# A change to a kernel

A Trainium2 kernel in Tile. Each change is traced through the code before it is run; then its result is given, and at the end why.

## The inputs

From the reference program:

~~~python
D_MODEL = 1024
BATCH = 1
SEQ = 256
DEPTH = 2
ATTN_WIDTH = D_MODEL // 2
ATTN_HEAD_DIM = 64
ATTN_HEADS = ATTN_WIDTH // ATTN_HEAD_DIM
MOBA_BLOCK = 256
MOBA_TOPK = 3
Q_CHUNK = 128
SSD_INNER = D_MODEL // 2
SSD_HEAD_DIM = 64
SSD_HEADS = SSD_INNER // SSD_HEAD_DIM
SSD_GROUPS = 2
SSD_STATE = 128
SSD_CONV = 4
SSD_CHUNK = 256
SSD_CONV_CH = SSD_INNER + 2 * SSD_GROUPS * SSD_STATE
IN_COLS = 3 * ATTN_WIDTH + SSD_INNER + SSD_CONV_CH + SSD_HEADS
MIX_WIDTH = ATTN_WIDTH + SSD_INNER
CONF_KERNEL = 31
FFN_HIDDEN = -(-8 * D_MODEL // (3 * 256)) * 256
N_EVEN = (DEPTH + 1) // 2
N_ODD = DEPTH // 2
DN_ALPHA = (2 * DEPTH) ** 0.25
DN_BETA = (8 * DEPTH) ** -0.25
LN_EPS = 1e-5
RMS_EPS = 1e-5
kernel_name = 'moba_mamba2_conformer_deepnorm_hybrid'
_first_inputs = setup_inputs
_narrow_inputs = setup_inputs
~~~

The reference program's inputs, by name, type and shape:

~~~text
x: float32 [1, 256, 1024]
mix_w_in: float32 [1, 1024, 3080]
ssd_conv_w: float32 [1, 4, 1024]
ssd_conv_b: float32 [1, 1024]
ssd_dt_bias: float32 [1, 8]
ssd_a_log: float32 [1, 8]
ssd_d: float32 [1, 8]
ssd_norm_w: float32 [1, 512]
mix_w_out: float32 [1, 1024, 1024]
conv_w_pw1: float32 [1, 1024, 2048]
conv_b_pw1: float32 [1, 2048]
conv_dw_w: float32 [1, 31, 1024]
conv_dw_b: float32 [1, 1024]
conv_ln_g: float32 [1, 1024]
conv_ln_b: float32 [1, 1024]
conv_w_pw2: float32 [1, 1024, 1024]
conv_b_pw2: float32 [1, 1024]
ffn_w_gate: float32 [2, 1024, 2816]
ffn_w_up: float32 [2, 1024, 2816]
ffn_w_down: float32 [2, 2816, 1024]
ln_mix_g: float32 [2, 1024]
ln_mix_b: float32 [2, 1024]
ln_ffn_g: float32 [2, 1024]
ln_ffn_b: float32 [2, 1024]
~~~

## The kernel

This version passes the check below. Parts that the changes do not touch are left out, as marked.

~~~python
from contextlib import ExitStack, contextmanager
import numpy as np
import concourse.bass as bass
import concourse.tile as tile
from concourse import mybir
from concourse.masks import make_identity
from concourse._compat import with_exitstack
F32 = mybir.dt.float32
F32R = mybir.dt.float32r
AF = mybir.ActivationFunctionType
ALU = mybir.AluOpType
AX = mybir.AxisListType
PSUM = bass.MemoryType.PSUM
P = 128
S = 256
D = 1024
KT = D // P
HID = 2816
NJ = HID // P
CONF = 31
PAD = CONF - 1
ALPHA = 4.0 ** 0.25
EPS = 1e-5
NEG = -1e30
C_CW, C_CB, C_DS, C_NW, C_BPW, C_DW, C_DB, C_LG, C_LB, C_DQ = (
    0, 32, 40, 44, 48, 64, 312, 320, 328, 336)
R_SSD, NSSD, R_LN, R_BP2 = 0, 16, 16, 16 + 8 * 1024
N_IN, N_OUT, N_FFN, N_PW1, N_PW2 = 12, 4, 33, 8, 4
NCHUNK = N_IN + N_OUT + 2 * N_FFN + N_PW1 + N_PW2
RING = 5
RAW = 3
NX = 3
FIRST = 2
WARM = 7
HALVES = [(0, 1024), (1024, 2048)]
START = [(0, 512), (512, 1024), (1024, 1536), (1536, 2048)]
QUADS = [5, 4, 4, 5, 4, 5, 5, 5]
POOL_T = [7, 7, 6, 7, 6, 3, 4, 3]
LAG = 4
HALVED = 1
HS_BUFS, HP_BUFS, AP_BUFS = 3, 7, 4
PATIENCE = dict(PE=0, ACT=200, DVE=150, GP=60, SP=200)
AHEAD = 400
NPRM = C_DQ + 4 * sum(QUADS)
class Pools:
    def __init__(self, tc):
        self.tc, self.ring, self.first, self.closed = tc, {}, {}, []
        self.live = {}
    @contextmanager
    def pool(self, name, bufs=1, **kw):
        with self.tc.tile_pool(name=name, bufs=bufs, **kw) as p:
            yield Pool(self, p, name, bufs)
        self.closed += self.live.pop(name, [])
class Pool:
    def __init__(self, rec, pool, name, bufs):
        self.rec, self.pool, self.name, self.bufs = rec, pool, name, bufs
        self.after = list(rec.closed)
    def tile(self, shape, dtype, name, tag=None, bufs=None):
        kw = {k: v for k, v in (("tag", tag), ("bufs", bufs)) if v is not None}
        t = self.pool.tile(shape, dtype, name=name, **kw)
        n = t.tensor.name
        self.rec.ring[n] = ((self.name, tag or n), bufs or self.bufs, self.after)
        self.rec.live.setdefault(self.name, []).append(n)
        return t
def issue_order(tc, nc, pools):
    PE, ACT, DVE, GP, SP = (getattr(mybir.EngineType, n)
                            for n in ("PE", "Activation", "DVE", "Pool", "SP"))
    trace = nc.cur_bb.bb.instructions
    fixed = ("TilePoolBoundary", "TileManualSchedule")
    ins = [i for i in trace if str(i.opcode) not in fixed]
    def aps(xs):
        out = []
        for a in xs:
            b = getattr(a, "bass_ap", None)
            if b is not None:
                out.append(b)
        return out
    def region(b):
# ... lines 79 to 83 left out
        for s, n in reversed(ap[1:]):
            m = 0
            if s == 0:
                continue
            for k in range(n):
                m |= mask << (k * s)
            mask = m
        return t.name, p0, p0 + ap[0][1], mask << f0
    def in_dram(b):
        return pools.ring.get(b.tensor.name, ((None, None),))[0][0] == "dram"
    def free(b):
        n = 1
        for s, c in list(b.ap)[1:]:
            n *= c
        return n
    def in_psum(b):
        return pools.ring.get(b.tensor.name, ((None, None),))[0][0] in ("pacc", "pgu", "pms")
    def cost(i):
        o, r = aps(i.outs), aps(i.ins)
        op = str(i.opcode)
        if "Register" in op:
            return 50
        n = max([free(b) for b in o] + [free(b) for b in r if i.engine in (DVE,)])
        if i.engine == PE:
            if o and o[0].ap[0][1] < P and region(o[0])[1] > 0:
# ... lines 109 to 117 left out
        if i.engine == DVE:
# ... lines 119 to 121 left out
            return n * 1.042 + 69 + 61 * ptr
        if i.engine == GP:
            if op != "TensorTensor":
                return 1.04 * n + 60 if op != "TensorScalarPtr" else 260 + 3.33 * n if n > 4 else 180
            return 2.1 * n + 149 + (370 if n < 8 else 0)
        return 600
    eng = [i.engine for i in ins]
    cst = [cost(i) for i in ins]
    N = len(ins)
    deps = [dict() for _ in range(N)]
    acc = {}
    users = {}
    rings = {}
    dma_n = [0] * N
    for k, i in enumerate(ins):
        w = aps(i.outs)
        r = aps(i.ins)
        for b, wr in [(b, False) for b in r] + [(b, True) for b in w]:
            nm = b.tensor.name
            if nm not in pools.ring:
                dma_n[k] = max(dma_n[k], free(b) * b.ap[0][1])
                continue
            if eng[k] == SP:
                dma_n[k] = max(dma_n[k], free(b) * b.ap[0][1])
            p0, p1, m = (0, 128, 1) if in_psum(b) or in_dram(b) else region(b)[1:]
            if nm not in acc:
                acc[nm] = []
                key, bufs, after = pools.ring[nm]
                rings.setdefault(key, []).append(nm)
                for a in after:
                    for u in users.get(a, ()):
                        deps[k][u] = 1
            elif users[nm][0] != k:
                deps[k].setdefault(users[nm][0], 0)
            keep = []
            for e in acc[nm]:
                j, ewr, q0, q1, em = e
                hit = j != k and p0 < q1 and q0 < p1 and (em & m)
                same = eng[j] == PE and eng[k] == PE and wr and ewr and j != k
                if (wr or ewr) and (hit or same):
                    deps[k][j] = 1
                if not (wr and hit and p0 <= q0 and q1 <= p1 and em & ~m == 0):
                    keep.append(e)
            keep.append((k, wr, p0, p1, m))
            acc[nm] = keep
            users.setdefault(nm, []).append(k)
    for e in (GP, DVE):
        mine, mv = [], None
        for k, i in enumerate(ins):
            if eng[k] != e:
                continue
            if "Register" in str(i.opcode):
                for j in mine:
                    deps[k][j] = 1
                mv = k
            elif mv is not None:
                deps[k][mv] = 1
            mine.append(k)
    before = []
    for k in range(N):
        if eng[k] == PE:
            before.append(k)
        elif eng[k] == SP and len(before) > AHEAD:
            deps[k].setdefault(before[-1 - AHEAD], 0)
    last, group, prev = None, [], []
    func = [None] * N
    NAME = {PE: "PE", ACT: "ACT", DVE: "DVE", GP: "GP", SP: "SP"}
    for k, i in enumerate(ins):
        if eng[k] != ACT:
            continue
        f = str(getattr(i, "func", "")).split(".")[-1]
        if f not in ("Silu", "Exp", "Sigmoid"):
            continue
        func[k] = f
        if f != last:
            prev, group, last = group, [], f
        for j in prev:
            deps[k][j] = 0
        group.append(k)
    users = {t: sorted(set(u)) for t, u in users.items()}
    LAT = {PE: 205, ACT: 140, DVE: 145, GP: 95, SP: 900}
    PAIR = {(PE, PE): 0, (PE, GP): 290, (ACT, PE): 160, (ACT, GP): 182, (DVE, DVE): 118,
            (DVE, GP): 173, (GP, GP): 130}
    def lat(j, k):
        return PAIR.get((eng[j], eng[k]), LAT[eng[j]])
    succ = [[] for _ in range(N)]
    for k in range(N):
        for j in deps[k]:
            succ[j].append(k)
    dur = [max(c, d * 4 / 360.0) if eng[k] == SP else c for k, (c, d) in enumerate(zip(cst, dma_n))]
    tail = [0.0] * N
    heirs = [[] for _ in range(N)]
    for ts in rings.values():
        for a, b in zip(ts, ts[pools.ring[ts[0]][1]:]):
            for k in users[a]:
                if k < users[b][0]:
                    heirs[k].append(users[b][0])
    nxt = None
    for k in reversed(range(N)):
# ... lines 221 to 223 left out
        for s in heirs[k]:
            t = max(t, tail[s] + LAT[eng[k]])
        if eng[k] == PE:
            if nxt is not None:
                t = max(t, tail[nxt])
# ... lines 229 to 231 left out
    ring_pos, ring_live = {}, {}
    tile_left = {t: len(u) for t, u in users.items()}
    tiles_of = [[] for _ in range(N)]
    for t, u in users.items():
# ... lines 236 to 262 left out
    def slot_time(k):
        t0 = 0.0
        for t in tiles_of[k]:
            if users[t][0] == k:
                key = pools.ring[t][0]
                if rings[key][ring_pos[key]] != t or not frees[key]:
                    return None
                t0 = max(t0, min(frees[key]))
        return t0
    done = 0
    while done < N:
# ... lines 274 to 304 left out
        else:
# ... lines 306 to 312 left out
            elif e == GP:
                ov = max(0.0, min(st + d, dve[1]) - max(st, dve[0]))
                if ov > 0:
                    clock[DVE] += 0.5 * ov if d > 600 else 0
                    d = max(d + 0.1 * ov, dve[1] + 100 - st if d < 600 else 0)
                gp_from = st
            end = clock[e] = st + d
        order[e].append(k)
        done += 1
        for t in tiles_of[k]:
            key = pools.ring[t][0]
            if users[t][0] == k:
                frees[key].remove(min(frees[key]))
# ... lines 326 to 329 left out
        for s in succ[k]:
            left[s] -= 1
            avail[s] = max(avail[s], end + lat(k, s) if deps[s][k] else st)
            if left[s] == 0:
                ready[eng[s]].append(s)
    where = {}
    for k in sorted(range(N), key=lambda k: (start[k], k)):
        where[k] = len(where)
    seq = sorted(range(N), key=lambda k: where[k])
    pool_of = {}
    for t in users:
        pool_of.setdefault(pools.ring[t][0][0], []).append(min(where[k] for k in users[t]))
    marks = []
    later = [i for i in trace if str(i.opcode) in fixed]
    at = N
    for i in reversed(later):
        if str(i.opcode) == "TilePoolBoundary" and "op=alloc" in str(i):
            name = str(i).split("pool=")[1].split()[0]
            at = min([at] + pool_of.get(name, []))
        if "Begin" in str(i):
# ... lines 350 to 352 left out
    new, m = [], 0
    for n, k in enumerate(seq):
        while m < len(marks) and marks[m][0] <= n:
            new.append(marks[m][1])
            m += 1
        new.append(ins[k])
    new += [x[1] for x in marks[m:]]
    assert len(new) == len(trace)
    trace[:] = new
    return {ins[k].name: (start[k], dur[k]) for k in range(N)}
class Flow:
    def __init__(self, nc, pool, w):
        self.nc, self.pool, self.w = nc, pool, w
        self.raw, self.parts = [], []
        self.steps = 0
        self.todo = [(i, c) for i in range(NCHUNK) for c in (START if i == 0 else HALVES)]
        self.pos = 0
        self.done = 0
        self.tasks = []
        self.ready = set()
    def load(self, c=(0, 2048)):
        if c[0] == 0:
            i = len(self.raw)
            self.raw.append(self.pool.tile([P, 2048], F32, name=f"wr{i}", tag="wr", bufs=RAW))
        self.nc.sync.dma_start(self.raw[-1][:, slice(*c)], self.w[len(self.raw) - 1][:, slice(*c)])
    def split(self):
        nc = self.nc
        i, c = self.todo[self.steps]
        self.steps += 1
        if c[0] == 0:
            while len(self.raw) < min(i + RAW, NCHUNK):
                self.load()
            self.parts.append(
                (self.pool.tile([P, 2048], F32R, name=f"wh{i}", tag="wh", bufs=RING),
                 self.pool.tile([P, 2048], F32R, name=f"wl{i}", tag="wl", bufs=RING)))
        sl = slice(*c)
        hi, lo = self.parts[i]
        nc.scalar.activation(hi[:, sl], self.raw[i][:, sl], AF.Copy)
        nc.vector.tensor_sub(lo[:, sl], self.raw[i][:, sl], hi[:, sl])
    def may_split(self):
        return self.steps < len(self.todo) and self.todo[self.steps][0] < self.done + RING
    def next(self):
        i = self.pos
        self.pos += 1
        while self.steps < len(self.todo) and self.todo[self.steps][0] <= i:
            self.split()
        return self.parts[i]
    def free(self, n=1):
        self.done += n
    def add(self, gen, delay=0):
        self.tasks.append([gen, delay])
    def step(self):
        for t in list(self.tasks):
            if t[1] > 0:
                t[1] -= 1
                continue
            try:
                next(t[0])
            except StopIteration:
                self.tasks.remove(t)
    def tick(self):
        if self.may_split():
            self.split()
        self.step()
    def drain(self):
        while self.tasks:
            self.step()
    def until(self, *names):
        while not set(names) <= self.ready:
            self.step()
@with_exitstack
def trunk(ctx: ExitStack, tc: tile.TileContext, pools, w, prm, rows, x, xt, out):
    nc = tc.nc
    act, vec, pe, pool = nc.scalar, nc.vector, nc.tensor, nc.gpsimd
    cp = ctx.enter_context(pools.pool(name="cp", bufs=1))
    wp = ctx.enter_context(pools.pool(name="wp", bufs=1))
    pacc = ctx.enter_context(pools.pool(name="pacc", bufs=4, space=PSUM))
    pgu = ctx.enter_context(pools.pool(name="pgu", bufs=2, space=PSUM))
    pms = ctx.enter_context(pools.pool(name="pms", bufs=2, space=PSUM))
    dram = ctx.enter_context(pools.pool(name="dram", bufs=3, space=bass.MemoryType.DRAM))
    flow = Flow(nc, wp, w)
    tick = flow.tick
    def acc_bank(name):
        return pacc.tile([P, 512], F32, name=name, tag="acc")
    def acc4(n):
        return [[acc_bank(f"{n}{t}{f}") for f in range(2)] for t in range(2)]
    def misc(name):
        return pms.tile([P, 512], F32, name=name, tag="misc")
    def gu(name):
        return pgu.tile([P, 512], F32, name=name, tag="gu")
    def mm3(o, lh, ll, rh, rl, start, stop):
        pe.matmul(o, lh, rh, start=start, stop=False)
        pe.matmul(o, lh, rl, start=False, stop=False)
        pe.matmul(o, ll, rh, start=False, stop=stop)
    def half(t):
        return slice(t * P, (t + 1) * P)
    def cols(f):
        return slice(f * 512, (f + 1) * 512)
    xh = cp.tile([P, KT, S], F32R, name="xh")
    xl = cp.tile([P, KT, S], F32R, name="xl")
    xtok = cp.tile([P, 2, D], F32, name="xtok")
    prmt = cp.tile([P, C_DQ], F32, name="prmt")
    ident = cp.tile([P, P], F32, name="ident")
    make_identity(nc, ident)
    id4 = cp.tile([P, 32], F32, name="id4")
# ... lines 458 to 461 left out
    mhalf = cp.tile([P, 4], F32, name="mhalf")
    pool.memset(mhalf, -0.5)
    def rsqrt(dst, src, scale, n):
        t = cp.tile([P, n], F32, name="rs", tag=f"rs{n}", bufs=4)
        if scale == 1.0:
            pool.tensor_scalar(t, src, EPS, None, op0=ALU.add)
        else:
            pool.tensor_scalar(t, src, scale, EPS, op0=ALU.mult, op1=ALU.add)
        pool.tensor_tensor(dst, t, mhalf[:, :n], ALU.pow)
    spare = cp.tile([P, 1], F32, name="spare")
    def table(func):
        act.activation(spare, mhalf[:, :1], func)
    def ln_rows(i):
        t = cp.tile([P, 2, D], F32, name=f"gb{i}", tag="lngb")
        nc.sync.dma_start(t, rows[R_LN + i * 2 * D:R_LN + (i + 1) * 2 * D]
                          .rearrange("(a d) -> a d", a=2).partition_broadcast(P))
        return t
    class Norm:
        def __init__(self, n, acc, gb):
            self.n, self.acc, self.gb = n, acc, gb
            self.st = [cp.tile([P, 2, 6], F32, name=f"st{n}{t}", tag=f"st{t}") for t in range(2)]
            self.mv = [cp.tile([P, 2], F32, name=f"mv{n}{t}", tag=f"mv{t}") for t in range(2)]
            self.rstd = [cp.tile([P, 1], F32, name=f"rd{n}{t}", tag=f"rd{t}") for t in range(2)]
        def sum(self, t, f):
            r = xtok[:, t, cols(f)]
            vec.scalar_tensor_tensor(r, r, ALPHA, self.acc[t][f], op0=ALU.mult, op1=ALU.add)
            vec.bn_stats(self.st[t][:, f, :], r)
        def stat(self, t):
            vec.bn_aggr(self.mv[t], self.st[t])
            rsqrt(self.rstd[t], self.mv[t][:, 1:2], 1.0, 1)
            for f in range(2):
                r = xtok[:, t, cols(f)]
                vec.scalar_tensor_tensor(r, r, self.mv[t][:, 0:1], self.gb[:, 0, cols(f)],
                                         op0=ALU.subtract, op1=ALU.mult)
        def fin(self, t, f, aside=False):
            r, b = xtok[:, t, cols(f)], self.gb[:, 1, cols(f)]
            if aside:
                act.activation(r, r, AF.Copy, scale=self.rstd[t])
                pool.tensor_add(r, r, b)
            else:
                vec.scalar_tensor_tensor(r, r, self.rstd[t], b, op0=ALU.mult, op1=ALU.add)
        def flip(self, t, f):
            ps = misc(f"lt{self.n}{t}{f}")
            for i in range(4):
                pe.transpose(ps[:, half(i)], xtok[:, t, half(4 * f + i)], ident)
            src = ps.rearrange("p (i t) -> p i t", i=4)
            hi, lo = [v[:, 4 * f:4 * f + 4, half(t)] for v in (xh, xl)]
            act.activation(hi, src, AF.Copy)
            return lambda: vec.tensor_sub(lo, src, hi)
# ... lines 511 to 544 left out
        def middle():
            l0 = nm.flip(1, 0)
            l1 = nm.flip(1, 1)
            l0()
            l1()
        head(middle)
    def wstat(name, bank=gu):
        hi, lo = flow.next()
        o = bank(name).rearrange("p (c t) -> p c t", c=2)
        for c in range(2):
            for k in range(KT):
                sl = slice(k * 256 + c * P, k * 256 + (c + 1) * P)
                mm3(o[:, c, :], hi[:, sl], lo[:, sl], xh[:, k, :], xl[:, k, :],
                    k == 0, k == KT - 1)
                if k % 4 == 3:
                    if c == 1 and k == KT - 1:
                        flow.free()
                    tick()
        return o
# ... lines 564 to 583 left out
    def tail_of(acc, ch, ops):
        def tail(t, f, parts=None):
            for n in range(len(ch)) if parts is None else parts:
                hi, lo = ch[n]
                for j, (lh, ll) in enumerate(ops[n]):
                    sl = slice(j * 1024 + f * 512, j * 1024 + f * 512 + 512)
                    mm3(acc[t][f], lh[:, half(t)], ll[:, half(t)], hi[:, sl], lo[:, sl],
                        False, n == len(ch) - 1 and j == 1)
                if t == 1 and f == 1:
                    flow.free()
                tick()
        tail.n = len(ch)
        return tail
    def xstat_out(acc, ops, start):
        hi, lo = flow.next()
        for j, (lh, ll) in enumerate(ops):
            for t in range(2):
                for f in range(2):
                    sl = slice(j * 1024 + f * 512, j * 1024 + f * 512 + 512)
                    mm3(acc[t][f], lh[:, half(t)], ll[:, half(t)], hi[:, sl], lo[:, sl],
                        start and j == 0, False)
                if j == 1 and t == 1:
                    flow.free()
                tick()
    class Ffn:
        def __init__(self, n):
            self.n, self.h = n, {}
        def head(self, scope, middle):
            self.st, self.fp = scope
            by_halves(f"fh{self.n}", self.evac)(middle)
        def tiles(self, j):
            self.h[j] = tuple(self.fp.tile([P, S], F32R, name=f"{a}{self.n}_{j}", tag=a, bufs=7)
                              for a in ("hh", "hl"))
            return self.h[j]
        def evac(self, i, t, o):
            if t == 0:
                self.tiles(i)
            hh, hl = self.h[i]
            sg = self.fp.tile([P, P], F32, name="sgt", tag="sgt", bufs=3)
            act.activation(sg, o[:, :P], AF.Silu)
            vec.tensor_mul(sg, sg, o[:, P:])
            yield
            ps = misc(f"ht{i}{t}")
            pe.transpose(ps[:, :P], sg, ident)
            act.activation(hh[:, half(t)], ps[:, :P], AF.Copy)
            vec.tensor_sub(hl[:, half(t)], ps[:, :P], hh[:, half(t)])
        def side(self, j, o):
            hh, hl = self.tiles(j)
            sg = self.fp.tile([P, S], F32, name="sg", tag="sg", bufs=3)
            h = self.fp.tile([P, S], F32, name="h", tag="h", bufs=3)
            act.activation(sg, o[:, 0, :], AF.Silu)
            yield
            vec.tensor_mul(h, sg, o[:, 1, :])
            act.activation(hh, h, AF.Copy)
            vec.tensor_sub(hl, h, hh)
        def run(self):
            nd = NJ // 2
            acc = None
            for j in range(NX, NJ):
                o = wstat(f"f{self.n}_{j}")
                flow.add(self.side(j, o))
                if j % 2 == 1 and j < NJ - 1:
                    d = (j - 3) // 2
                    if acc is None:
                        acc = acc4(f"fa{self.n}")
                    xstat_out(acc, [self.h[2 * d + i] for i in range(2)], d == 0)
            flow.drain()
            ch = [flow.next() for _ in range(2)]
            tail = tail_of(acc, ch, [[self.h[2 * d + i] for i in range(2)]
                                     for d in (nd - 2, nd - 1)])
            return acc, tail
    l0 = ExitStack()
    lp = l0.enter_context(pools.pool(name="l0", bufs=1))
    def tk(name, dt=F32):
        return lp.tile([P, S], dt, name=name, tag="tk", bufs=20)
    xtr = xtok.rearrange("p t (k s) -> p (t k) s", s=S)
    wdt = lp.tile([P, 64], F32, name="wdt")
    rowt = lp.tile([P, NSSD], F32, name="rowt")
    xt3 = xt.rearrange("(k p) t -> p k t", p=P)
    for a, b in START:
        ks = slice(a // 256, b // 256)
        nc.sync.dma_start(xtr[:, ks, :], xt3[:, ks, :])
        flow.load((a, b))
    nc.sync.dma_start(prmt[:, :C_BPW], prm[:, :C_BPW])
    for c in HALVES:
        flow.load(c)
    nc.sync.dma_start(wdt, prm[:, NPRM:NPRM + 64])
    nc.sync.dma_start(prmt[:, C_BPW:], prm[:, C_BPW:C_DQ])
    wdp = lp.tile([P, KT, 32], F32, name="wdp")
    pool.memset(wdp, 0.0)
    pool.tensor_copy(wdp[:, :, :8], wdt.rearrange("p (k h) -> p k h", k=KT))
    warm = lp.tile([P, P], F32, name="warm")
    vec.memset(warm, 1.0)
    pw = misc("warm")
    for n in range(WARM):
        pe.matmul(pw[:, :P], warm, warm, start=True, stop=True)
    def first(name):
        o = [acc_bank(f"{name}{c}")[:, :S] for c in range(2)]
        for k in range(KT):
            for a, b in START if flow.pos == 0 else HALVES:
                if a != 256 * k:
                    continue
                if flow.pos == 0:
                    ks = slice(k, b // 256)
                    act.activation(xh[:, ks, :], xtr[:, ks, :], AF.Copy)
                    vec.tensor_sub(xl[:, ks, :], xtr[:, ks, :], xh[:, ks, :])
                flow.split()
            hi, lo = flow.parts[flow.pos]
            for c in range(2):
                sl = slice(k * 256 + c * P, k * 256 + (c + 1) * P)
                mm3(o[c], hi[:, sl], lo[:, sl], xh[:, k, :], xl[:, k, :], k == 0, k == KT - 1)
        flow.pos += 1
        flow.free()
        return o
    nc.sync.dma_start(rowt, rows[R_SSD:R_SSD + NSSD].partition_broadcast(P))
    dtb, alog = rowt[:, 0:8], rowt[:, 8:16]
    tri = lp.tile([P, 384], F32, name="tri")
    pool.memset(tri, 1.0)
    for c in (0, 256):
        pool.affine_select(tri[:, c:c + P], tri[:, c:c + P], pattern=[[1, P]],
                           compare_op=ALU.is_ge, fill=0.0, base=0, channel_multiplier=-1)
    dist = lp.tile([P, 384], F32, name="dist")
    for c, b in ((0, 0), (128, -128), (256, 0)):
        pool.iota(dist[:, c:c + P], pattern=[[1, P]], base=b, channel_multiplier=-1,
                  allow_small_or_imprecise_dtypes=True)
        if c != 128:
            pool.affine_select(dist[:, c:c + P], dist[:, c:c + P], pattern=[[-1, P]],
                               compare_op=ALU.is_ge, fill=NEG, base=0, channel_multiplier=1)
    sel = lp.tile([P, 8], F32R, name="sel")
    pool.tensor_copy(sel, id4[:, :8])
    qs = lp.tile([P, 8], F32, name="qs")
    pool.memset(qs, 0.0)
    for h in range(8):
        pool.memset(qs[(h % 2) * 64:(h % 2) * 64 + 64, h:h + 1], 0.125 * 2.0 ** (h + 1))
    xbc, ready = {}, flow.ready
    def conv4(o, tiles):
        a = [lp.tile([P, S], F32, name=f"ca{c}", tag="ca", bufs=4) for c in tiles]
        cw = [prmt[:, C_CW + 4 * c:C_CW + 4 * c + 4] for c in tiles]
        for i, c in enumerate(tiles):
            act.activation(a[i], o[i], AF.Identity, scale=cw[i][:, 3:4],
                           bias=prmt[:, C_CB + c:C_CB + c + 1])
# ... lines 725 to 731 left out
        yield
        for i, c in enumerate(tiles):
            xbc[c] = tk(f"xbc{c}")
            act.activation(xbc[c], a[i], AF.Silu)
            ready.add(c)
    u, dt, e, rr, r2, ser = [lp.tile([P, 2, 8], F32, name=n) for n in
                             ("u", "dt", "e", "rr", "r2", "ser")]
    nadt = lp.tile([P, 2, 4, 32], F32, name="nadt")
    pool.memset(nadt, 0.0)
    aexp = lp.tile([P, 8], F32, name="aexp")
    acs = lp.tile([P, 16], F32, name="acs")
    pd = lp.tile([P, S], F32, name="pd")
    ct = lp.tile([P, S], F32R, name="ct")
    cbm = lp.tile([P, 2, 384], F32, name="cbm")
    xdt = lp.tile([P, 2, 8, 64], F32, name="xdt")
    ys = [lp.tile([P, S], F32, name=f"y{c}") for c in range(4)]
    tri0, ones = tri[:, 0:P], tri[:, P:2 * P]
    def ssd():
        ps = misc("pd")
        for r in range(2):
            for j in range(4):
                pe.matmul(ps[32 * j:32 * j + 32, :S], wdp[:, 4 * r + j, :], xtr[:, 4 * r + j, :],
                          start=r == 0, stop=r == 1, tile_position=(0, 32 * j))
        act.activation(pd, ps[:, :S], AF.Copy)
        yield
        pdt = misc("pdt")
        for t in range(2):
            pe.matmul(pdt[:, t * 8:t * 8 + 8], pd[:, half(t)], id4[:, :8], start=True, stop=True)
        vec.tensor_add(u, pdt[:, :16].rearrange("p (t h) -> p t h", t=2),
                       dtb[:, None, :].to_broadcast([P, 2, 8]))
        vec.tensor_scalar(e, u, -1.0, None, op0=ALU.mult)
        vec.tensor_tensor(e, e, u, ALU.min)
        while not {4, 5, 6, 7} <= ready:
            yield
        for g in range(2):
            pcb = misc(f"pcb{g}")
            pe.matmul(pcb[:, 0:256], xbc[4 + g][:, 0:P], xbc[6 + g], start=True, stop=True)
            pe.matmul(pcb[:, 256:384], xbc[4 + g][:, P:], xbc[6 + g][:, P:], start=True, stop=True)
            vec.tensor_mul(cbm[:, g, :], pcb[:, :384], tri)
            yield
# ... lines 772 to 776 left out
        vec.tensor_scalar(rr, e, 2.0, None, op0=ALU.add)
# ... lines 778 to 787 left out
        vec.scalar_tensor_tensor(ser, ser, 2.0, rr, op0=ALU.add, op1=ALU.mult)
        vec.scalar_tensor_tensor(dt, u, 0.0, ser, op0=ALU.max, op1=ALU.add)
# ... lines 790 to 793 left out
        nt = [nadt[:, t, 0, :8] for t in range(2)]
        pe.matmul(pcs[:, 0:8], tri0, nt[0], start=True, stop=True)
        pe.matmul(pcs[:, 8:16], ones, nt[0], start=True, stop=False)
        pe.matmul(pcs[:, 8:16], tri0, nt[1], start=False, stop=True)
        vec.tensor_scalar(acs, pcs[:, :16], -1.0, None, op0=ALU.mult)
        pct = misc("pct")[:, :S]
        nt = [nadt[:, t].rearrange("p a h -> p (a h)") for t in range(2)]
        pe.matmul(pct[:, 0:P], nt[0], tri0, start=True, stop=True)
        pe.matmul(pct[:, P:S], nt[0], ones, start=True, stop=False)
        pe.matmul(pct[:, P:S], nt[1], tri0, start=False, stop=True)
        act.activation(ct, pct, AF.Copy)
        vec.tensor_sub(ct[32:64, :], pct[32:64, :], ct[32:64, :])
        yield
        for t in range(2):
            px = misc(f"px{t}")
            for c in range(4):
                pe.transpose(px[:, half(c)], xbc[c][:, half(t)], ident)
            px3 = px.rearrange("p (h d) -> p h d", h=8)
            vec.tensor_mul(xdt[:, t], px3, dt[:, t, :][:, :, None].to_broadcast([P, 8, 64]))
            yield
        ems = {}
        def decay(h):
            pb = misc(f"pb{h}")
            pe.matmul(pb[:, :S], sel[:, h:h + 1].to_broadcast([P, P]), ct, start=True, stop=True)
            em = lp.tile([P, 384], F32, name=f"em{h}", tag="em", bufs=4)
            act.activation(em[:, 0:256], pb[:, 0:256], AF.Relu, bias=acs[:, h:h + 1])
            act.activation(em[:, 256:384], pb[:, P:256], AF.Relu, bias=acs[:, 8 + h:9 + h])
            act.activation(em, em, AF.Exp, scale=-1.0)
            vec.tensor_mul(em, em, cbm[:, h // 4, :])
            ems[h] = em
        def apply(c):
            py = acc_bank(f"py{c}")
            side2(py, lambda s, h: xdt[:, s, h, :], ems, c)
            vec.scalar_tensor_tensor(ys[c], xbc[c], prmt[:, C_DS + c:C_DS + c + 1], py[:, :S],
                                     op0=ALU.mult, op1=ALU.add)
# ... lines 829 to 837 left out
    def qk_evac(o, n, query):
        for c in range(2):
            if query:
                for h in (2 * (n + c), 2 * (n + c) + 1):
                    qh[h] = tk(f"qh{h}")
                    act.activation(qh[h], o[:, c, :], AF.Copy, scale=qs[:, h:h + 1])
            else:
                kk[n + c - 4] = tk(f"kk{n + c - 4}")
                act.activation(kk[n + c - 4], o[:, c, :], AF.Copy)
        ready.add(f"qk{n}")
        yield
# ... lines 849 to 863 left out
    v = lp.tile([P, 2, 512], F32, name="v")
    sm = lp.tile([P, 8, 2], F32, name="sm")
    mx = lp.tile([P, 8, 2], F32, name="mx")
    mh, ml = {}, {}
    pts = {}
    def softmax(hs):
        scs = {}
        def scores(h):
# ... lines 872 to 874 left out
            sc = lp.tile([P, 384], F32, name=f"sc{h}", tag="sc", bufs=3)
# ... lines 876 to 884 left out
        def flip(h):
            pt = misc(f"pt{h}")
            for i in range(3):
                pe.transpose(pt[:, half(i)], scs[h][:, half(i)], ident)
            pts[h] = lp.tile([P, 384], F32, name=f"pts{h}", tag="pts", bufs=4)
            act.activation(pts[h], pt[:, :384], AF.Copy)
        for h in hs:
            scores(h)
# ... lines 893 to 899 left out
    def attend(hs):
        for c in range(hs[0] // 2, hs[-1] // 2 + 1):
            po = misc(f"po{c}")
            side2(po, lambda s, h: v[:, s, h * 64:h * 64 + 64], pts, c)
            parts(c, po)
            yield
    def side2(o, lhs, rhs, c):
        for l, blk, s in ((0, 0, 0), (1, 1, 0), (1, 2, 1)):
            for b in range(2):
                pe.matmul(o[b * 64:b * 64 + 64, half(l)], lhs(s, 2 * c + b),
                          rhs[2 * c + b][:, half(blk)], start=s == 0, stop=s == l)
    def parts(k, p):
        mh[k], ml[k] = tk(f"mh{k}", F32R), tk(f"ml{k}", F32R)
        act.activation(mh[k], p[:, :S], AF.Copy)
        vec.tensor_sub(ml[k], p[:, :S], mh[k])
    def gated(n, o):
        sq = [lp.tile([P, S], F32, name=f"sq{n}{i}", tag="ca", bufs=4) for i in range(2)]
        for i in range(2):
            y, zs = ys[2 * n + i], lp.tile([P, S], F32, name=f"zs{n}{i}", tag="zs", bufs=2)
# ... lines 919 to 922 left out
        yield
        ps = misc(f"ms{n}")
        for t in range(2):
            pe.matmul(ps[:, t:t + 1], sq[0][:, half(t)], ones[:, :1], start=True, stop=True)
        ms, rs = [lp.tile([P, 2], F32, name=f"{a}{n}", tag=a, bufs=2) for a in ("ms", "rs")]
        act.activation(ms, ps[:, :2], AF.Copy)
        rsqrt(rs, ms, 1.0 / 256, 2)
        yield
        rg = misc(f"rg{n}")[:, :S]
        for t in range(2):
            pe.matmul(rg[:, half(t)], rs[:, t:t + 1].to_broadcast([P, P]), ident,
                      start=True, stop=True)
        yield
        for i in range(2):
            y, k = ys[2 * n + i], 4 + 2 * n + i
            vec.scalar_tensor_tensor(y, y, prmt[:, C_NW + k - 4:C_NW + k - 3], rg,
                                     op0=ALU.mult, op1=ALU.mult)
            parts(k, y)
        ready.add(f"z{n}")
    for n, tiles in enumerate(((4, 5), (6, 7), (0, 1), (2, 3))):
        if n < FIRST:
            o = first(f"xbc{tiles[0]}")
        else:
            o = wstat(f"xbc{tiles[0]}")
            o = [o[:, 0, :], o[:, 1, :]]
        flow.add(conv4(o, tiles))
        if n == 0:
            flow.add(ssd(), 5)
    for t, o in enumerate(xstat_in("v", acc_bank)):
        act.activation(v[:, t, :], o, AF.Copy)
    def qk_pair(c):
        for name, n in (("q", c), ("k", 4 + c)):
            flow.add(qk_evac(wstat(f"{name}{n}"), n, name == "q"))
    qk_pair(0)
    flow.add(softmax(range(0, 4)), 1)
    z = [wstat(f"z{n}", acc_bank) for n in range(2)]
    nc.sync.dma_start(xtok, x[0].rearrange("(t p) d -> p t d", p=P))
    gb = ln_rows(0)
    flow.until("p3", "y")
# ... lines 962 to 977 left out
    def to_ffn0():
        l0.close()
        dgp = ctx.enter_context(pools.pool(name="dg", bufs=1))
        dg["q"] = dgp.tile([P, 4 * sum(QUADS), 32], F32, name="dq")
        dg["p"] = dgp.tile([P, 4 * sum(QUADS)], F32, name="dp")
        return scope("f0")
    def scope(name):
        st = ExitStack()
        return st, st.enter_context(pools.pool(name=name, bufs=1))
    dw = prmt[:, C_DW:C_DW + 8 * CONF].rearrange("p (c k) -> p c k", c=8)
    def diagonals():
        n = 0
        nc.sync.dma_start(dg["p"], prm[:, C_DQ:NPRM])
        for c in range(8):
            m = 4 * QUADS[c]
            if m:
                sl = slice(n, n + m)
                pool.tensor_tensor(dg["q"][:, sl, :], id4[:, None, :].to_broadcast([P, m, 32]),
                                   dg["p"][:, sl, None].to_broadcast([P, m, 32]), ALU.mult)
                n += m
                yield
# ... lines 999 to 1004 left out
    def to_conv():
        f0.st.close()
        co.append(ctx.enter_context(pools.pool(name="co", bufs=1)))
        return scope("ci")
    class Conv:
        def head(self, middle):
            self.st, self.p = to_conv()
            self.zt = co[0].tile([P, 2, D], F32, name="zt")
            self.st8 = co[0].tile([P, 2, 8, 6], F32, name="st8")
            self.mv = co[0].tile([P, 2, 2], F32, name="cmv")
            self.rstd = co[0].tile([P, 2], F32, name="crs")
            self.bp2 = co[0].tile([P, D], F32R, name="bp2")
            self.ones = co[0].tile([P, P], F32R, name="ones")
            table(AF.Sigmoid)
            self.pt, self.open = {}, {}
            by_halves("pwh", self.evac)(middle)
        def evac(self, c, t, o):
            xc = self.p.tile([P, 256], F32, name=f"xc{c}{t}", tag="xc", bufs=3)
            act.activation(xc, o, AF.Copy)
            yield
            if t == 0:
                self.pt[c] = acc_bank(f"pt{c}").rearrange("p (c t) -> p c t", c=2)
            for i in range(2):
                pe.transpose(self.pt[c][:, i, half(t)], xc[:, half(i)], ident)
            if t == 1:
                self.glu(c, self.pt.pop(c))
        def glu(self, c, o):
            sg = self.p.tile([P, S], F32, name=f"sg{c}", tag="sg", bufs=2)
            act.activation(sg, o[:, 1, :], AF.Sigmoid, bias=prmt[:, C_BPW + 8 + c:C_BPW + 9 + c])
            hp = self.p.tile([P, PAD + S], F32, name=f"hp{c}", tag="hp", bufs=HP_BUFS)
            vec.memset(hp[:, :PAD], 0.0)
            vec.scalar_tensor_tensor(hp[:, PAD:], o[:, 0, :], prmt[:, C_BPW + c:C_BPW + c + 1], sg,
                                     op0=ALU.add, op1=ALU.mult)
            self.spread(c, hp)
        def spread(self, c, hp):
            nq, n0 = QUADS[c], CONF - POOL_T[c]
            hs = None
            if nq:
                wd = S + 4 * nq - 4
                hd = dram.tile([P, wd + 3], F32, name=f"hd{c}", tag="hd")
                nc.sync.dma_start(hd, hp[:, :wd + 3])
                if c == 7:
                    hs = cp.tile([P, 2, D], F32, name="hs7", tag="lngb")
                    hs = hs.rearrange("p a d -> p (a d)")[:, :4 * wd]
                    hs = hs.rearrange("p (i t) -> p i t", i=4)
                else:
                    hs = self.p.tile([P, 4, wd], F32, name=f"hs{c}", tag="hs", bufs=HS_BUFS)
# ... lines 1052 to 1054 left out
            ap = self.p.tile([P, S], F32, name=f"ap{c}", tag="ap", bufs=AP_BUFS)
            act.activation(ap, hp[:, n0:n0 + S], AF.Identity, scale=dw[:, c, n0:n0 + 1],
                           bias=prmt[:, C_DB + c:C_DB + c + 1])
            for k in range(n0 + 1, CONF):
                pr = self.p.tile([P, S], F32, name=f"pr{c}{k}", tag="pr", bufs=4)
# ... lines 1060 to 1065 left out
        def taps(self, c, t=None):
# ... lines 1067 to 1075 left out
            a = self.p.tile([P, S], F32, name=f"hc{c}", tag="hc", bufs=2)
# ... lines 1077 to 1084 left out
        def norm(self, t):
            vec.bn_aggr(self.mv[:, t, :], self.st8[:, t])
            rsqrt(self.rstd[:, t:t + 1], self.mv[:, t, 1:2], 1.0, 1)
            for f in range(2):
                z = self.zt[:, t, cols(f)]
                vec.tensor_scalar(z, z, self.mv[:, t, 0:1], self.rstd[:, t:t + 1],
                                  op0=ALU.subtract, op1=ALU.mult)
        def swish(self, t):
# ... lines 1093 to 1095 left out
            for f in range(2):
# ... lines 1097 to 1100 left out
                for i in range(4):
                    c = 4 * f + i
                    hi, lo = xh[:, c, half(t)], xl[:, c, half(t)]
                    sw = co[0].tile([P, P], F32, name=f"sw{c}{t}", tag="sw", bufs=2)
# ... lines 1105 to 1109 left out
        def bias(self):
            raw = self.zt[:, 0, :]
            vec.tensor_scalar(self.ones, ident, 0.0, 1.0, op0=ALU.mult, op1=ALU.add)
            pool.memset(raw, 0.0)
            for r in (0, 32):
                nc.sync.dma_start(raw[r:r + 1, :], rows[R_BP2:R_BP2 + D].partition_broadcast(1))
            act.activation(self.bp2, raw, AF.Copy)
            vec.tensor_sub(self.bp2[32:33, :], raw[32:33, :], self.bp2[32:33, :])
# ... lines 1118 to 1146 left out
    def to_ffn1():
        cv.st.close()
        return scope("f1")
# ... lines 1150 to 1154 left out
    f1.st.close()
def _chunks(i):
    w_in, w_out = i['mix_w_in'][0], i['mix_w_out'][0]
    def ws(*blocks):
        c = np.concatenate([b.reshape(KT, P, 1, P) for b in blocks], axis=2)
        return c.transpose(1, 0, 2, 3).reshape(P, 2048)
    def cols(m, c):
        return m[:, c * P:(c + 1) * P]
    def rows2(m, c):
        return m[c * 256:(c + 1) * 256].reshape(2, P, D).transpose(1, 0, 2).reshape(P, 2048)
    def half(m, c):
        return m[c * 512:(c + 1) * 512].reshape(4, P, 512).transpose(1, 0, 2).reshape(P, 2048)
    out = []
    out += [ws(cols(w_in, c), cols(w_in, c + 1)) for c in (20, 22, 16, 18)]
    out += [half(w_in[:, 1024:1536], h) for h in range(2)]
    out += [ws(cols(w_in, c), cols(w_in, c + 1)) for c in (0, 4, 12, 14, 2, 6)]
    out += [rows2(w_out, c) for c in (2, 3, 0, 1)]
    def ffn(n):
        g, u, d = i['ffn_w_gate'][n], i['ffn_w_up'][n], i['ffn_w_down'][n]
        for j in range(NJ):
            out.append(ws(cols(g, j), cols(u, j)))
            if j % 2 == 1 and j >= 3:
                out.append(rows2(d, (j - 3) // 2))
        out.append(rows2(d, NJ // 2 - 1))
    ffn(0)
    for c in range(8):
        out.append(ws(cols(i['conv_w_pw1'][0], c), cols(i['conv_w_pw1'][0], 8 + c)))
    out += [rows2(i['conv_w_pw2'][0], c) for c in range(4)]
    ffn(1)
    return np.stack(out)
def _params(i):
    def tiles(a, n):
        return a.reshape(n, P, -1).transpose(1, 0, 2).reshape(P, -1)
    def quads(c):
        q = QUADS[c]
        a = i['conv_dw_w'][0][:4 * q, c * P:(c + 1) * P].reshape(q, 4, 4, 32)
        return a.transpose(1, 3, 0, 2).reshape(P, 4 * q)
    prm = np.concatenate([
        tiles(i['ssd_conv_w'][0].T, 8), tiles(i['ssd_conv_b'][0], 8),
        tiles(np.repeat(i['ssd_d'][0], 64), 4), tiles(i['ssd_norm_w'][0], 4),
        tiles(i['conv_b_pw1'][0], 16),
        tiles(i['conv_dw_w'][0].T, 8), tiles(i['conv_dw_b'][0], 8),
        tiles(i['conv_ln_g'][0], 8), tiles(i['conv_ln_b'][0], 8)]
        + [quads(c) for c in range(8) if QUADS[c]]
        + [tiles(i['mix_w_in'][0][:, 3072:3080], 8)], axis=1)
    rows = np.concatenate(
        [i['ssd_dt_bias'][0], i['ssd_a_log'][0]]
        + [i[n][l] for l in range(2) for n in
           ('ln_mix_g', 'ln_mix_b', 'ln_ffn_g', 'ln_ffn_b')]
        + [i['conv_b_pw2'][0]])
    return prm, rows
def kernel(**inputs):
    import concourse.bacc as _bacc
    import concourse.tile as _tile
    from concourse.bass_utils import run_bass_kernel_spmd as _run
    i = {k: np.asarray(v) for k, v in inputs.items()}
    prm, rows = _params(i)
    host = {'in_w_dram': _chunks(i), 'in_prm_dram': prm, 'in_rows_dram': rows,
            'in_x_dram': i['x'], 'in_xt_dram': i['x'][0].T}
    nc = _bacc.Bacc("TRN2", target_bir_lowering=False, num_devices=1)
    arrays, args = {}, []
    for name, a in host.items():
        a = np.ascontiguousarray(a)
        arrays[name] = a
        args.append(nc.dram_tensor(name, a.shape, mybir.dt.from_np(a.dtype),
                                   kind="ExternalInput").ap())
    args.append(nc.dram_tensor("out_0_dram", (1, S, D), F32, kind="ExternalOutput").ap())
    with _tile.TileContext(nc) as tc:
        pools = Pools(tc)
        with tc.manual_schedule():
            trunk(tc, pools, *args)
        issue_order(tc, nc, pools)
    r = _run(nc, [arrays], core_ids=[0])
    return r.results[0]["out_0_dram"]
~~~

## The check

Each version is built for the chip and then run in the instruction-level simulator with its race detector on. The run must end, and the outputs must be finite and agree with the reference within bounds. A version can fail by a data race, a semaphore race, a deadlock, NaN or inf, wrong values, a read of memory that it has not written, or a refusal by the build. The simulator fills memory that was never written with NaN and refuses most reads of bytes that still belong to an earlier tile. Tile gives a tile its slot at its first write; tiles of one tag take their slots in the order in which the code first writes them, while other ready work may be reordered; a deadlock over slots is found when the kernel is built.

## Change 1, to the kernel above

~~~diff
--- before.py
+++ after.py
@@ -30,10 +30,10 @@
 RING = 5
 RAW = 3
 NX = 3
-FIRST = 2
-WARM = 7
+WARM = 9
 HALVES = [(0, 1024), (1024, 2048)]
-START = [(0, 512), (512, 1024), (1024, 1536), (1536, 2048)]
+START = [(0, 0, 256), (0, 256, 512), (1, 0, 1024), (0, 512, 1024), (0, 1024, 1536),
+         (1, 1024, 2048), (0, 1536, 2048)]
 QUADS = [5, 4, 4, 5, 4, 5, 5, 5]
 POOL_T = [7, 7, 6, 7, 6, 3, 4, 3]
 LAG = 4
@@ -46,6 +46,7 @@
     def __init__(self, tc):
         self.tc, self.ring, self.first, self.closed = tc, {}, {}, []
         self.live = {}
+        self.keep = set()
     @contextmanager
     def pool(self, name, bufs=1, **kw):
         with self.tc.tile_pool(name=name, bufs=bufs, **kw) as p:
@@ -177,6 +178,15 @@
             elif mv is not None:
                 deps[k][mv] = 1
             mine.append(k)
+    last_of = {}
+    for k, i in enumerate(ins):
+        if i.name in pools.keep:
+            if eng[k] in last_of:
+                deps[k].setdefault(last_of[eng[k]], 0)
+            last_of[eng[k]] = k
+    for k in range(N):
+        if eng[k] == SP and k > last_of[SP]:
+            deps[k].setdefault(last_of[SP], 0)
     before = []
     for k in range(N):
         if eng[k] == PE:
@@ -363,9 +373,9 @@
 class Flow:
     def __init__(self, nc, pool, w):
         self.nc, self.pool, self.w = nc, pool, w
-        self.raw, self.parts = [], []
+        self.raw, self.parts = [None], []
         self.steps = 0
-        self.todo = [(i, c) for i in range(NCHUNK) for c in (START if i == 0 else HALVES)]
+        self.todo = [(i, c) for i in range(2, NCHUNK) for c in HALVES]
         self.pos = 0
         self.done = 0
         self.tasks = []
@@ -374,21 +384,24 @@
         if c[0] == 0:
             i = len(self.raw)
             self.raw.append(self.pool.tile([P, 2048], F32, name=f"wr{i}", tag="wr", bufs=RAW))
-        self.nc.sync.dma_start(self.raw[-1][:, slice(*c)], self.w[len(self.raw) - 1][:, slice(*c)])
+        self.nc.sync.dma_start(self.raw[-1][:, slice(*c)], self.w[len(self.raw) - 2][:, slice(*c)])
     def split(self):
-        nc = self.nc
         i, c = self.todo[self.steps]
         self.steps += 1
         if c[0] == 0:
             while len(self.raw) < min(i + RAW, NCHUNK):
                 self.load()
-            self.parts.append(
-                (self.pool.tile([P, 2048], F32R, name=f"wh{i}", tag="wh", bufs=RING),
-                 self.pool.tile([P, 2048], F32R, name=f"wl{i}", tag="wl", bufs=RING)))
-        sl = slice(*c)
-        hi, lo = self.parts[i]
-        nc.scalar.activation(hi[:, sl], self.raw[i][:, sl], AF.Copy)
-        nc.vector.tensor_sub(lo[:, sl], self.raw[i][:, sl], hi[:, sl])
+            self.place()
+        self.cut(i, c, self.raw[i][:, slice(*c)])
+    def place(self):
+        i = len(self.parts)
+        self.parts.append(
+            (self.pool.tile([P, 2048], F32R, name=f"wh{i}", tag="wh", bufs=RING),
+             self.pool.tile([P, 2048], F32R, name=f"wl{i}", tag="wl", bufs=RING)))
+    def cut(self, i, c, src):
+        hi, lo = [v[:, slice(*c)] for v in self.parts[i]]
+        self.nc.scalar.activation(hi, src, AF.Copy)
+        self.nc.vector.tensor_sub(lo, src, hi)
     def may_split(self):
         return self.steps < len(self.todo) and self.todo[self.steps][0] < self.done + RING
     def next(self):
@@ -421,7 +434,7 @@
         while not set(names) <= self.ready:
             self.step()
 @with_exitstack
-def trunk(ctx: ExitStack, tc: tile.TileContext, pools, w, prm, rows, x, xt, out):
+def trunk(ctx: ExitStack, tc: tile.TileContext, pools, w, prm, rows, x, xw, out):
     nc = tc.nc
     act, vec, pe, pool = nc.scalar, nc.vector, nc.tensor, nc.gpsimd
     cp = ctx.enter_context(pools.pool(name="cp", bufs=1))
@@ -656,17 +669,23 @@
     lp = l0.enter_context(pools.pool(name="l0", bufs=1))
     def tk(name, dt=F32):
         return lp.tile([P, S], dt, name=name, tag="tk", bufs=20)
-    xtr = xtok.rearrange("p t (k s) -> p (t k) s", s=S)
+    xwt = [xtok, cp.tile([P, 2, D], F32, name="xw1", tag="lngb")]
+    def piece(a, b):
+        o = 2 * a % 2048
+        return xwt[a // 1024].rearrange("p t d -> p (t d)")[:, o:o + 2 * (b - a)]
+    def xtr(k):
+        for n, a, b in START:
+            if n == 0 and a <= 256 * k < b:
+                return piece(a, b)[:, 256 * k - a:256 * k - a + 256]
     wdt = lp.tile([P, 64], F32, name="wdt")
     rowt = lp.tile([P, NSSD], F32, name="rowt")
-    xt3 = xt.rearrange("(k p) t -> p k t", p=P)
-    for a, b in START:
-        ks = slice(a // 256, b // 256)
-        nc.sync.dma_start(xtr[:, ks, :], xt3[:, ks, :])
-        flow.load((a, b))
+    start_at = len(nc.cur_bb.bb.instructions)
+    for n, a, b in START:
+        if n == 0:
+            nc.sync.dma_start(piece(a, b), xw[:, 2 * a:2 * b])
+        else:
+            flow.load((a, b))
     nc.sync.dma_start(prmt[:, :C_BPW], prm[:, :C_BPW])
-    for c in HALVES:
-        flow.load(c)
     nc.sync.dma_start(wdt, prm[:, NPRM:NPRM + 64])
     nc.sync.dma_start(prmt[:, C_BPW:], prm[:, C_BPW:C_DQ])
     wdp = lp.tile([P, KT, 32], F32, name="wdp")
@@ -677,24 +696,32 @@
     pw = misc("warm")
     for n in range(WARM):
         pe.matmul(pw[:, :P], warm, warm, start=True, stop=True)
-    def first(name):
-        o = [acc_bank(f"{name}{c}")[:, :S] for c in range(2)]
-        for k in range(KT):
-            for a, b in START if flow.pos == 0 else HALVES:
-                if a != 256 * k:
-                    continue
-                if flow.pos == 0:
-                    ks = slice(k, b // 256)
-                    act.activation(xh[:, ks, :], xtr[:, ks, :], AF.Copy)
-                    vec.tensor_sub(xl[:, ks, :], xtr[:, ks, :], xh[:, ks, :])
-                flow.split()
-            hi, lo = flow.parts[flow.pos]
-            for c in range(2):
-                sl = slice(k * 256 + c * P, k * 256 + (c + 1) * P)
-                mm3(o[c], hi[:, sl], lo[:, sl], xh[:, k, :], xl[:, k, :], k == 0, k == KT - 1)
-        flow.pos += 1
-        flow.free()
+    def first():
+        o = [[acc_bank(f"first{n}{c}")[:, :S] for c in range(2)] for n in range(2)]
+        for n in range(2):
+            flow.place()
+        for n, a, b in START:
+            if n == 0:
+                xs, ks = piece(a, b)[:, :b - a], slice(a // 256, b // 256)
+                xs = xs.rearrange("p (k s) -> p k s", s=S)
+                act.activation(xh[:, ks, :], xs, AF.Copy)
+                vec.tensor_sub(xl[:, ks, :], xs, xh[:, ks, :])
+                flow.cut(0, (a, b), piece(a, b)[:, b - a:])
+            for k in range(a // 256, b // 256):
+                if n == 1 and k % 2 == 0:
+                    c = k * 256, k * 256 + 512
+                    flow.cut(1, c, flow.raw[1][:, slice(*c)])
+                hi, lo = flow.parts[n]
+                for c in range(2):
+                    sl = slice(k * 256 + c * P, k * 256 + (c + 1) * P)
+                    mm3(o[n][c], hi[:, sl], lo[:, sl], xh[:, k, :], xl[:, k, :],
+                        k == 0, k == KT - 1)
+        flow.pos = 2
+        flow.free(2)
         return o
+    ahead = first()
+    pools.keep.update(i.name for i in nc.cur_bb.bb.instructions[start_at:]
+                      if i.engine != mybir.EngineType.Pool)
     nc.sync.dma_start(rowt, rows[R_SSD:R_SSD + NSSD].partition_broadcast(P))
     dtb, alog = rowt[:, 0:8], rowt[:, 8:16]
     tri = lp.tile([P, 384], F32, name="tri")
@@ -750,7 +777,7 @@
         ps = misc("pd")
         for r in range(2):
             for j in range(4):
-                pe.matmul(ps[32 * j:32 * j + 32, :S], wdp[:, 4 * r + j, :], xtr[:, 4 * r + j, :],
+                pe.matmul(ps[32 * j:32 * j + 32, :S], wdp[:, 4 * r + j, :], xtr(4 * r + j),
                           start=r == 0, stop=r == 1, tile_position=(0, 32 * j))
         act.activation(pd, ps[:, :S], AF.Copy)
         yield
@@ -940,8 +967,8 @@
             parts(k, y)
         ready.add(f"z{n}")
     for n, tiles in enumerate(((4, 5), (6, 7), (0, 1), (2, 3))):
-        if n < FIRST:
-            o = first(f"xbc{tiles[0]}")
+        if n < 2:
+            o = ahead[n]
         else:
             o = wstat(f"xbc{tiles[0]}")
             o = [o[:, 0, :], o[:, 1, :]]
@@ -1209,8 +1236,11 @@
     from concourse.bass_utils import run_bass_kernel_spmd as _run
     i = {k: np.asarray(v) for k, v in inputs.items()}
     prm, rows = _params(i)
-    host = {'in_w_dram': _chunks(i), 'in_prm_dram': prm, 'in_rows_dram': rows,
-            'in_x_dram': i['x'], 'in_xt_dram': i['x'][0].T}
+    chunks = _chunks(i)
+    xt = i['x'][0].T.reshape(KT, P, S).transpose(1, 0, 2).reshape(P, KT * S)
+    xw = np.concatenate([m[:, a:b] for n, a, b in START if n == 0 for m in (xt, chunks[0])], axis=1)
+    host = {'in_w_dram': chunks[1:], 'in_prm_dram': prm, 'in_rows_dram': rows,
+            'in_x_dram': i['x'], 'in_xw_dram': xw}
     nc = _bacc.Bacc("TRN2", target_bir_lowering=False, num_devices=1)
     arrays, args = {}, []
     for name, a in host.items():
~~~

### Trace

1. The diff, hunk by hunk.
- Constants: `FIRST` goes, `WARM` becomes 9, and `START` becomes seven `(n, a, b)` triples.
- `Pools.keep` is a set of instruction names.
- `issue_order`: kept instructions are chained per engine with kind-0 edges, and later SP work goes behind the last kept SP instruction.
- `Flow`: `raw = [None]`, `todo` begins at chunk 2, and the DRAM index is `len(self.raw) - 2`. `place` and `cut` come out of `split`. Tags `wr`, `wh`, `wl`.
- `trunk`: argument `xw`. `xwt` is `xtok` plus `xw1` in tag `lngb`. New `piece` and `xtr(k)`, and new start DMAs.
- `first()` handles chunks 0 and 1 together in four `acc` banks, writing `xh`, `xl` and `wh`/`wl` 0 and 1. The `keep` set is filled after it.
- `ssd` uses `xtr(4 * r + j)`, and the tile loop uses `ahead[n]`.
- Host: `chunks[1:]` and the packed `xw`.

2. Do the weight indices still match? At `(1, 0, 1024)`, `load` finds `len(raw)` = 1, appends `wr1`, and then reads `self.w[2 - 2]` = w[0] = chunks[1]. At `(1, 1024, 2048)` no tile is appended and w[0] is used again. The first `split` is i=2: `len(raw)` = 2 < 5, so wr2, wr3 and wr4 are loaded from w[1], w[2] and w[3], which are chunks 2, 3 and 4. The last is `wr{NCHUNK-1}` from w[NCHUNK-2], the last row of `chunks[1:]`. The indices agree.

3. Do the rings hold? `wr` has 3 slots: wr1, wr2 and wr3 fill them and wr4 takes wr1's. Wr1's readers are the `flow.cut(1, ...)` calls, traced earlier in `first`. For `wh`/`wl`, `place()` twice gives parts 0 and 1, and `split` places part 2 as `len(self.parts)` = 2. `flow.free(2)` sets done = 2, so chunks up to 6 may be split, as after the two old `first` calls. Closed.

4. Does the packed layout match `piece`?
- (0,256): o=0, columns 0:512 of `xtok`.
- (256,512): o=512, columns 512:1024.
- (512,1024): o=1024, columns 1024:2048.
- (1024,1536): `xwt[1]`, columns 0:1024.
- (1536,2048): o = 3072 % 2048 = 1024, columns 1024:2048.

The host places x columns a:b and then chunk-0 columns a:b, starting at offset 2a. The DMA takes `xw[:, 2 * a:2 * b]`. `piece[:, :b - a]` is x and `piece[:, b - a:]` is the weight. For `xtr(5)` the entry is (1024,1536), offset 1280 - 1024 = 256, width 256: x block 5. Host column k*256+s holds x[s, k*128+p], as before. The layout holds.

5. Is `xw1` safe in tag `lngb` with one buffer? Its shape [P, 2, D] F32 equals that of `ln_rows`, so no space is added. Its readers are the copies, subtractions and cuts in `first`, plus `ssd`'s first step through `xtr`. The `ssd` task has delay 5, and wstat for n=2 and n=3 gives 8 ticks, so its matmuls are traced at the sixth tick. `gb = ln_rows(0)` and the DMA that refills `xtok` come after the z chunks. The next tile follows all of those readers.

6. PSUM. `first00`, `first01`, `first10` and `first11` take the four `acc` slots, each a [P, 512] F32 tile, one bank. The two chunks' accumulation groups interleave. The Trainium skill's page on PSUM says a starting matmul clears written-bits over its whole bank and the quadrants written. Different banks leave the partial sums apart. Both conv4 tasks are added before the next tick, as before. The body of conv4 is partly left out; its first printed lines read the banks and need nothing new.

7. Do the kept edges make a cycle? Each goes from an earlier trace index to a later one on the same engine, and the data edges also point forward in the trace. Rowt's DMA and later ones wait only for kept SP instructions, which depend on nothing later. `last_of[SP]` exists because the start DMAs are traced after `start_at`. No cycle arises here.

8. Now `first()` by hand, with the question: is each `xh[:, k, :]` written before a matmul reads it? The loop is `for n, a, b in START`, and `xh` is written only under `if n == 0`, for `ks = slice(a // 256, b // 256)`.
- Trip 1, (0,0,256): writes `xh`/`xl` block 0 and wh0 0:256; matmuls n=0, k=0 with start.
- Trip 2, (0,256,512): writes block 1; matmuls k=1.
- Trip 3, (1,0,1024): n=1, so no `xh` write. `range(a // 256, b // 256)` is range(0, 4). At k=0 the cut fills wh1 0:512, and k=0 and k=1 read blocks 0 and 1, which exist. At k=2 the cut fills 512:1024 and `mm3(o[1][c], ..., xh[:, 2, :], xl[:, 2, :], ...)` runs. Blocks 2 and 3 have not been written.
- Trip 4, (0,512,1024): only here are blocks 2 and 3 written.
- Trip 5, (0,1024,1536): writes blocks 4 and 5.
- Trip 6, (1,1024,2048): k = 4 to 7, where blocks 6 and 7 are unwritten.
- Trip 7, (0,1536,2048): writes blocks 6 and 7.

9. Could an earlier writer fill blocks 2 and 3? `xh` and `xl` are allocated first in `cp`, with their own names as tags. In the printed code the writers are `flip`, `first` and later phases, and nothing before `first` touches them. The lines left out near `id4` stand before any x data is loaded, and none of the start DMAs target `xh`. The old code called `first` for chunk 0 completely before chunk 1, which closed this gap.

10. Could scheduling repair the order? In `issue_order`, trip 3's reads of block 2 enter `acc`, and trip 4's ACT write overlaps them with `wr` true, so `deps[k][j] = 1` makes the write wait for the read. Tile's own tracking follows the issued trace and treats the pair as write-after-read. The kept chain also holds PE in trace order. Every schedule therefore has the matmul read first. There is no race, since the order is fixed; it is fixed the wrong way.

11. What is read? The bytes belong to `xh` and `xl` themselves and have never been written, so the simulator holds NaN there. The product would put NaN into `first10` and `first11`, and through conv4 into xbc 6 and 7. The build has no visible objection: the tile already has its slot from trip 1, and the shapes are [P, 256] F32R as elsewhere.

12. Weighing. Indices, layout, rings, the reuse of `lngb` and the banks all close. The fault of step 8 is certain on every schedule and met within the first matmuls of the kernel: the n=1, k=2 matmul reads `xh` block 2 before any instruction writes it. NaN on the way is its consequence, so it ranks second. The forecast is a failure by a read of memory never written.

Verdict before the run: it reads memory that it has not written, or goes out of bounds (chance of passing: 3 in 100).

### Result

The version read memory that it had not written, or went out of bounds.

~~~text
RuntimeError: Attempt to read data for sbuf tensor xh_74 (id: 6) accessed memory that's uninitialized
~~~

## Trying a fix

Step 8 of the trace found this fault. The message's `xh_74` is the tile `xh`: on trip (1, 0, 1024) the matmuls of k = 2 read its block 2, which trip (0, 512, 1024) writes later. The same slip stands at (1, 1024, 2048) before (0, 1536, 2048). The repair reorders `START` at both places.

~~~diff
--- before.py
+++ after.py
@@ -33,6 +33,6 @@
 WARM = 9
 HALVES = [(0, 1024), (1024, 2048)]
-START = [(0, 0, 256), (0, 256, 512), (1, 0, 1024), (0, 512, 1024), (0, 1024, 1536),
-         (1, 1024, 2048), (0, 1536, 2048)]
+START = [(0, 0, 256), (0, 256, 512), (0, 512, 1024), (1, 0, 1024), (0, 1024, 1536),
+         (0, 1536, 2048), (1, 1024, 2048)]
 QUADS = [5, 4, 4, 5, 4, 5, 5, 5]
 POOL_T = [7, 7, 6, 7, 6, 3, 4, 3]
~~~

Blocks 0 to 3 are written before the first half of chunk 1 reads them, and blocks 4 to 7 before the second half. The order among the n = 0 entries stays, so the packed `xw` and `piece` still agree; `load` still meets a = 0 first for `wr1`. No tile or bank is added. The remaining risk is a second fault hidden so far, in the reuse of `lngb` or in the kept chains, whose printed lines recount cleanly. Chance of passing: 91 in 100.

The patched version passed the check.

The run shows that the new order of `START` is enough for the check: the patched version passed, though it was not run on a chip. The patch cures the fault. Neither swapped pair was tested alone. It gives up the early place of the chunk 1 halves, in the DMA order as well as in `first()`. A separate order table for the loop in `first()` would be another place, and would leave the change's DMA order.

## Why change 1 failed

The rule comes from the message and the code: every block of `xh` and `xl` must be written before a matmul reads it. An n = 1 entry of `START` writes none, so the n = 0 entries before it must cover its whole range. The old kernel was protected because `first` finished chunk 0, hence all of `xh`, before chunk 1. Nothing in this code would write those bytes first on a chip either, so the matmul there would read whatever they held; this was not run.

The trace in hindsight. Step 8 decided it, by running trip 3 by hand to k = 2; step 9 excluded a printed earlier writer and step 10 excluded a schedule that repairs it. Step 7 is false in "later ones wait only for kept SP instructions": later SP instructions also get the `AHEAD` edge to a PE instruction once more than 400 PE instructions stand before them, plus data and slot edges. The `AHEAD` and data edges also point forward in the trace, so no cycle follows from them. Step 9 leaned on left-out lines near `id4`, and step 6 on the partly left-out conv4. The first result settles the first doubt: nothing there wrote the bytes of `xh` that were read. The pass of the patched version leaves conv4 as the trace took it. NaN in step 11 is shown by no message: the run stopped at the read of `xh`. The packing, rings and banks of steps 2 to 6 also stand in the patched version.

To carry over. When two accumulations that share an operand are interleaved by a hand-written order table, walk the table entry by entry and check that each entry's full index range of the shared operand was produced by earlier entries, or by the entry itself before its reads, not only its first index.
